# A change to a kernel

A Trainium2 kernel in Tile for eight cores. Each change is traced through the code before it is run; then its result is given, and at the end why.

## The inputs

From the reference program:

~~~python
D_MODEL = 1024
BATCH = 1
SEQ = 1024
DEPTH = 1
MIX_WIDTH = D_MODEL
DIFF_WIDTH = MIX_WIDTH // 2
RET_WIDTH = MIX_WIDTH - DIFF_WIDTH
N_DIFF_HEADS = 4
DIFF_V_DIM = DIFF_WIDTH // N_DIFF_HEADS
DIFF_QK_DIM = DIFF_V_DIM // 2
N_RET_HEADS = 4
RET_V_DIM = RET_WIDTH // N_RET_HEADS
RET_QK_DIM = RET_V_DIM // 2
DIFF_QK_COLS = N_DIFF_HEADS * 2 * DIFF_QK_DIM
RET_QK_COLS = N_RET_HEADS * RET_QK_DIM
SPLIT_SIZES = (DIFF_QK_COLS, DIFF_QK_COLS, DIFF_WIDTH, RET_QK_COLS, RET_QK_COLS, RET_WIDTH, RET_WIDTH)
SPLIT_POINTS = (512, 1024, 1536, 1792, 2048, 2560)
IN_COLS = 3072
ROPE_THETA = 500000.0
ROPE_FRACTION = 4
RET_THETA = 10000.0
Q_BLOCK = 128
RET_CHUNK = 128
N_KEYS = 128
N_EXPERTS = N_KEYS * N_KEYS
PEER_HEADS = 8
PEER_TOPK = 16
PEER_KEY_DIM = 256
PEER_TOKEN_BLOCK = 128
EPS = 1e-6
kernel_name = 'hybrid_diffattn_retnet_peer_encoder'
_drawn_inputs = setup_float32
def setup_float32(seed: int = 0) -> dict:
    key = jax.random.key(0)
    ks = jax.random.split(key, 16)
    f32 = jnp.float32
    nrm = jax.random.normal
    x = nrm(ks[0], (BATCH, SEQ, D_MODEL), f32)
    attn_norm_g = 1.0 + 0.02 * nrm(ks[1], (DEPTH, D_MODEL), f32)
    w_in = nrm(ks[2], (DEPTH, D_MODEL, IN_COLS), f32) * D_MODEL ** -0.5
    diff_lambda = 0.1 * nrm(ks[3], (DEPTH, 4, DIFF_QK_DIM), f32)
    diff_norm_g = 1.0 + 0.02 * nrm(ks[4], (DEPTH, DIFF_V_DIM), f32)
    gammas = 1.0 - jnp.exp2(-5.0 - jnp.arange(N_RET_HEADS, dtype=f32))
    base = jnp.log(-jnp.log(gammas))
    ret_log_decay = base[None, None, :] + 0.05 * nrm(ks[5], (DEPTH, 2, N_RET_HEADS), f32)
    ret_norm_g = 1.0 + 0.02 * nrm(ks[6], (DEPTH, N_RET_HEADS, RET_V_DIM), f32)
    w_out = nrm(ks[7], (DEPTH, MIX_WIDTH, D_MODEL), f32) * MIX_WIDTH ** -0.5
    ffn_norm_g = 1.0 + 0.02 * nrm(ks[8], (DEPTH, D_MODEL), f32)
    peer_w_query = nrm(ks[9], (DEPTH, D_MODEL, PEER_HEADS * PEER_KEY_DIM), f32) * D_MODEL ** -0.5
    peer_sub_keys = nrm(ks[10], (DEPTH, PEER_HEADS, 2, N_KEYS, PEER_KEY_DIM // 2), f32) * (PEER_KEY_DIM // 2) ** -0.5
    peer_u = nrm(ks[11], (DEPTH, N_EXPERTS, D_MODEL), f32) * D_MODEL ** -0.5
    peer_v = nrm(ks[12], (DEPTH, N_EXPERTS, D_MODEL), f32) * PEER_HEADS ** -0.5
    final_norm_g = 1.0 + 0.02 * nrm(ks[13], (D_MODEL,), f32)
    return {'x': x, 'attn_norm_g': attn_norm_g, 'w_in': w_in, 'diff_lambda': diff_lambda,
            'diff_norm_g': diff_norm_g, 'ret_log_decay': ret_log_decay, 'ret_norm_g': ret_norm_g,
            'w_out': w_out, 'ffn_norm_g': ffn_norm_g, 'peer_w_query': peer_w_query,
            'peer_sub_keys': peer_sub_keys, 'peer_u': peer_u, 'peer_v': peer_v,
            'final_norm_g': final_norm_g}
def setup_float32(seed=0):
    import zlib
    import numpy as np
    out = dict(_drawn_inputs(seed))
    spreads = {}
    factors = {'diff_lambda': 5.582,
     'diff_norm_g': 10.19,
     'ret_norm_g': 11.058,
     'ffn_norm_g': 7.558,
     'final_norm_g': 20.765}
    for name, (base, spread) in spreads.items():
        noise = np.random.default_rng([zlib.crc32(name.encode()), seed]).standard_normal(out[name].shape)
        drawn = base * np.exp(spread * noise) if base else spread * noise
        out[name] = __import__('jax').numpy.asarray(drawn.astype(out[name].dtype))
    for name, factor in factors.items():
        out[name] = (out[name] * factor).astype(out[name].dtype)
    return out
def setup_inputs():
    return {k: jnp.asarray(v).astype(jnp.bfloat16) for k, v in setup_float32(0).items()}
~~~

## The kernel

This version passes the check below. Parts that the changes do not touch are left out, as marked.

~~~python
import math
import ml_dtypes
import numpy as np
import concourse.bass as bass
from concourse import mybir
BF = mybir.dt.bfloat16
F32 = mybir.dt.float32
I32 = mybir.dt.int32
ALU = mybir.AluOpType
ACT = mybir.ActivationFunctionType
AX = mybir.AxisListType
RG = [list(range(8))]
PSUM = bass.MemoryType.PSUM
DRAM = bass.MemoryType.DRAM
EPS = 1e-6
PAIRS = [(a, b) for a in range(16) for b in range(16 // (a + 1))]
NPAIR = len(PAIRS)
NCH = 8
def input_shard_spec():
    e = (None, ("core_a", "core_b", "hbm"), None)
    return {"x": e, "peer_u": e, "peer_v": e}
def _tables():
    pos = np.arange(1024, dtype=np.float64)
    cos = np.ones((128, 1024))
    sin = np.zeros((128, 1024))
    perm = np.zeros((128, 128), np.float32)
    for base, half, inv in (
        (0, 8, 500000.0 ** (-np.arange(8) * 2.0 / 16)),
        (64, 32, 1.0 / (10000.0 ** np.linspace(0.0, 1.0, 32))),
    ):
        for i in range(half):
            ang = pos * np.float32(inv[i])
            for d in (base + i, base + half + i):
                cos[d] = np.cos(ang)
                sin[d] = np.sin(ang)
            perm[base + half + i, base + i] = -1.0
            perm[base + i, base + half + i] = 1.0
    core = np.zeros((8, 8), np.float32)
    for c in range(8):
        core[c, c // 2] = 1.0
        core[c, 4] = -512.0 * (c % 2)
    bf = ml_dtypes.bfloat16
    cs = np.concatenate([np.eye(128), perm, cos, sin], axis=1).astype(bf)
    row = np.concatenate([np.repeat(np.arange(128), 2), np.repeat(np.arange(16), 16)])[None].astype(bf)
    irow = np.array([list(range(128)) + [a * 16 + b for a, b in PAIRS]], np.int32)
    p = np.arange(128)
    bones = (p[:, None] // 8 == p[None] // 8).astype(np.float32)
    gsel = (np.arange(8)[:, None] == p[None] % 8).astype(bf)
    return cs, row, irow, core, bones, gsel
def kernel(tc, ins, outs):
    nc = tc.nc
    out = outs[0]
    V, S, P, T, Y = nc.vector, nc.scalar, nc.gpsimd, nc.tensor, nc.sync
    cs_np, row_np, irow_np, core_np, bones_np, gsel_np = _tables()
    cs_d = nc.inline_tensor(cs_np, name="cs_tab")
    row_d = nc.inline_tensor(row_np, name="row_tab")
    irow_d = nc.inline_tensor(irow_np, name="irow_tab")
    core_d = nc.inline_tensor(core_np, name="core_tab")
    bones_d = nc.inline_tensor(bones_np, name="bones_tab")
    gsel_d = nc.inline_tensor(gsel_np, name="gsel_tab")
    pid = nc.partition_id()
    head = pid // 2
    half = pid % 2
    w_in, x = ins["w_in"][0], ins["x"][0]
    MAN = {mybir.EngineType.PE, mybir.EngineType.DVE, mybir.EngineType.Activation}
    def after(inst, prev):
        tc.add_manual_dep(
            inst.ins, prev.ins.name, mybir.DependencyInfo(mybir.DependencyClass.Sync, mybir.DependencyReason.DATA), reason="gate"
        )
    def send(name, dst, src, kind, pat, **kw):
        with tc.collective(replica_groups=RG, shared_outs=[dst], sems=1, stream=name) as cc:
            n = cc.remote_dma_broadcast_einops(dst, src, remote_sem=cc.sems[0], **{kind: pat}, **kw)
            cc.wait_inc(cc.sems[0], n, acquire=[dst])
# ... lines 74 to 81 stand in the diff
        core = keep.tile([128, 8], F32, name="core")
        lnb = keep.tile([128, 1], F32, name="lnb")
        irow = keep.tile([128, 128 + NPAIR], I32, name="irow")
        row = keep.tile([128, 512], BF, name="row")
        bones = keep.tile([128, 128], F32, name="bones")
        gfs = keep.tile([128, 128], BF, name="gfs")
        utpool = tc.tile_pool(name="utpool", bufs=1, side="right")
        UT = utpool.__enter__().tile([128, 8, 2048], BF, name="UT")
        wq = [keep.tile([128, 8, 256], BF, name=f"wq{h}") for h in range(8)]
        skT = keep.tile([128, 16, 128], BF, name="skT")
        xown = keep.tile([128, 1024], BF, name="xown")
        xm = keep.tile([128, 1024], F32, name="xm")
        xnT = keep.tile([128, 8, 128], BF, name="xnT")
        st = keep.tile([128, 16], F32, name="st")
        V.memset(lnb[:], math.log(0.125))
        S.activation(st[:, 0:1], lnb[:], ACT.Exp)
        nh = keep.tile([128, 1], F32, name="nh")
        V.memset(nh[:], -0.5)
        def powr(y, v):
            P.tensor_tensor(y, v, nh[:], ALU.pow)
        with (
            tc.tile_pool(name="ph1", bufs=1) as p1,
            tc.tile_pool(name="ph1b", bufs=2) as p1b,
            tc.tile_pool(name="ustage", bufs=6) as ust,
        ):
            Y.dma_start(out=xown[:], in_=x[:, :])
            wqk = p1.tile([128, 8, 2, 128], BF, name="wqk")
            wv = p1.tile([128, 8, 320], BF, name="wv")
            def wload(dst, col, n):
                return Y.dma_start(out=dst, in_=w_in[:, bass.ds(col, n)].rearrange("(t p) c -> p t c", p=128))
            gat = p1.tile([128, 16], BF, name="gat")
            Y.dma_start(out=cs[:], in_=cs_d[:, 0:256])
            Y.dma_start(out=gat[:, 0:8], in_=ins["attn_norm_g"][0].rearrange("(t p) -> p t", p=128))
            wload(wqk[:, :, 1, 0:64], pid * 64 + 512, 64)
            wload(wqk[:, :, 1, 64:128], head * 64 + 1792, 64)
            wload(wqk[:, :, 0, 0:64], pid * 64, 64)
            wload(wqk[:, :, 0, 64:128], head * 64 + 1536, 64)
            cst = p1.tile([128, 2048], BF, name="cst")
            cosT, sinT = cst[:, 0:1024], cst[:, 1024:2048]
            Y.dma_start(out=cst[:], in_=cs_d[:, 256:2304])
            Y.dma_start(out=core[:], in_=core_d[bass.ds(pid, 1), :].partition_broadcast(128))
            ld = p1.tile([128, 8], BF, name="ld")
            lamp = p1.tile([128, 256], BF, name="lamp")
            Y.dma_start(out=ld[:], in_=ins["ret_log_decay"].rearrange("a d h -> a (d h)").partition_broadcast(128))
            Y.dma_start(out=lamp[:], in_=ins["diff_lambda"].rearrange("a d h -> a (d h)").partition_broadcast(128))
            with tc.manual_schedule(engines=MAN):
                gatf = p1.tile([128, 8], F32, name="gatf")
                V.tensor_copy(gatf[:], gat[:, 0:8])
                jk0 = p1b.tile([128, 512], BF, name="raw")
                jk1 = p1b.tile([128, 512], BF, name="u1")
                S.activation(jk0[:], xown[:, 0:512], ACT.Square, accum_out=st[:, 0:1])
                V.tensor_tensor_reduce(jk1[:], xown[:, 512:1024], xown[:, 512:1024], 1.0, 1024 * EPS, ALU.mult, ALU.add, st[:, 1:2])
                V.tensor_scalar(st[:, 2:3], st[:, 0:1], st[:, 1:2], 1.0 / 1024, ALU.add, ALU.mult)
                powr(st[:, 3:4], st[:, 2:3])
                h = p1.tile([128, 1024], BF, name="h")
                V.tensor_scalar(h[:], xown[:], st[:, 3:4], None, ALU.mult)
                ps = psm.tile([128, 8, 128], BF, name="sm")
                for k in range(8):
                    T.transpose(ps[:, k, :], h[:, k * 128 : (k + 1) * 128], ident)
                xT = p1.tile([128, 8, 128], BF, name="xT")
                V.tensor_tensor(xT[:, 0:5], ps[:, 0:5], gatf[:, 0:5, None].to_broadcast([128, 5, 128]), ALU.mult)
                for k in range(5, 8):
                    S.activation(xT[:, k], ps[:, k], ACT.Copy, scale=gatf[:, k : k + 1])
                hT = keep.tile([128, 8, 8, 128], BF, name="hT", tag="xe")
                send("h", hT[:].rearrange("p r k t -> p r (k t)"), xT[:].rearrange("p k t -> p (k t)"), "repeat", "R p f -> S p R f")
                W = 1408
                ldf = p1.tile([128, 8], F32, name="ldf")
                S.activation(ldf[:], ld[:], ACT.Exp)
                tmp8 = p1.tile([128, 2, 4], F32, name="tmp8")
                V.tensor_tensor(tmp8[:], ldf[:].rearrange("p (d h) -> p d h", d=2), core[:, None, 0:4].to_broadcast([128, 2, 4]), ALU.mult)
                lgs = p1.tile([128, 2], F32, name="lgs")
                V.reduce_sum(lgs[:], tmp8[:], axis=AX.X)
                V.tensor_scalar(lgs[:, 0:1], lgs[:, 0:1], -1.0, None, ALU.mult)
                delta_t = p1b.tile([128, 2048], F32, name="pt")
                e1_t = p1b.tile([128, 2048], F32, name="pt")
                delta, e1 = delta_t[:, 0:W], e1_t[:, 0:W]
                P.iota(delta, [[1, W]], base=-384, channel_multiplier=-1, allow_small_or_imprecise_dtypes=True)
                V.tensor_scalar(e1, delta, core[:, 4:5], lgs[:, 0:1], ALU.add, ALU.mult)
# ... lines 160 to 166 stand in the diff
                lam2 = p1.tile([128, 2], F32, name="lam2")
                V.reduce_sum(lam2[:], lprod[:], axis=AX.X)
                S.activation(lam2[:], lam2[:], ACT.Exp)
                nlam = p1.tile([128, 1], F32, name="nlam")
# ... lines 171 to 207 stand in the diff
                utiles.append(ut)
            wo = p1.tile([128, 8, 1024], BF, name="wo")
            for i in range(2):
                gdma(wo[:, i * 4 : i * 4 + 4], ins["w_out"][0][i * 512 : i * 512 + 512].rearrange("(t p) c -> p t c", p=128))
            gdma(gat[:, 8:9], ins["diff_norm_g"].rearrange("a v -> v a"))
            gdma(gat[:, 12:16], ins["ret_norm_g"][0].rearrange("h v -> v h"))
            gffb = p1.tile([128, 1024], BF, name="gffb")
            gdma(gffb[:], ins["ffn_norm_g"][0][None, :].partition_broadcast(128))
            gdma(irow[:], irow_d[:, :].partition_broadcast(128))
            gdma(row[:], row_d[:, :].partition_broadcast(128))
            gdma(bones[:], bones_d[:, :])
            gsl = p1.tile([8, 256], BF, name="gsl")
            gdma(gsl[:, 0:128], gsel_d[:, :])
            gdma(gsl[:, 128:256], ins["final_norm_g"].rearrange("(g n) -> g n", g=8))
            for hh in range(8):
                gdma(wq[hh][:], ins["peer_w_query"][0][:, hh * 256 : hh * 256 + 256].rearrange("(t p) c -> p t c", p=128))
            sk = p1.tile([128, 16, 128], BF, name="sk", tag="wqk")
            gdma(sk[:], ins["peer_sub_keys"][0].rearrange("h p n d -> n (h p) d"))
            for j in range(6, 16):
                ut = ust.tile([128, 1024], BF, name="ut")
                gdma(ut[:], u_in[j * 128 : (j + 1) * 128, :])
# ... lines 229 to 315 stand in the diff
            rv4 = rcv[:].rearrange("p (h m) f -> p h m f", m=2)
            mixt = p1.tile([128, 2048], BF, name="mixt", tag="cst")
            mix = mixt[:, 0:1024].rearrange("p (k t) -> p k t", k=8)
            mixT = mixt[:, 1024:2048].rearrange("p (k t) -> p k t", k=8)
            av = p1.tile([128, 4, 128], F32, name="av")
            ro = p1.tile([128, 4, 128], F32, name="ro")
            rstat = p1.tile([128, 4, 2], F32, name="rstat")
            vv = p1.tile([128, 8], F32, name="vv")
            rr = p1.tile([128, 8], F32, name="rr")
            ssa = p1.tile([128, 4], F32, name="ssa")
            xn = p1.tile([128, 1024], BF, name="xn", tag="h")
            nh4 = nh[:].to_broadcast([128, 4])
# ... lines 328 to 341 stand in the diff
                    V.bn_aggr(rstat[:, hh], bs[:])
                P.tensor_scalar(vv[:, 0:4], ssa[:], 1.0 / 128, EPS, ALU.mult, ALU.add)
                P.tensor_tensor(rr[:, 0:4], vv[:, 0:4], nh4, ALU.pow)
                V.tensor_scalar(vv[:, 4:8], rstat[:, :, 1], EPS, None, ALU.add)
                P.tensor_tensor(rr[:, 4:8], vv[:, 4:8], nh4, ALU.pow)
                for hh in range(4):
                    S.activation(mix[:, hh], av[:, hh], ACT.Copy, scale=rr[:, hh : hh + 1])
                ps = psm.tile([128, 4, 128], BF, name="sm")
                for k in range(4):
                    T.transpose(ps[:, k], mix[:, k], ident)
                for k in range(4):
                    S.activation(mixT[:, k], ps[:, k], ACT.Copy, scale=gmf[:, k : k + 1])
                for hh in range(4):
                    V.tensor_scalar(mix[:, 4 + hh], ro[:, hh], rstat[:, hh, 0:1], rr[:, 4 + hh : 5 + hh], ALU.subtract, ALU.mult)
                V.tensor_tensor(
                    mix[:, 4:8].rearrange("p h (m f) -> p h m f", m=2), mix[:, 4:8].rearrange("p h (m f) -> p h m f", m=2), rv4[:, :, :, 256:320], ALU.mult
                )
                psx = pbig.tile([128, 1024], F32, name="big")
                def wout(n, k):
                    T.matmul(psx[:, n * 512 : n * 512 + 512], lhsT=mixT[:, k], rhs=wo[:, k, n * 512 : n * 512 + 512], start=k == 0, stop=k == 7)
                ps = psm.tile([128, 4, 128], BF, name="sm")
# ... lines 363 to 368 stand in the diff
                for n in range(2):
                    for k in range(4, 8):
                        wout(n, k)
                    V.tensor_tensor(xm[:, n * 512 : n * 512 + 512], psx[:, n * 512 : n * 512 + 512], xown[:, n * 512 : n * 512 + 512], ALU.add)
                    if n == 0:
                        jk = p1b.tile([128, 512], BF, name="raw")
                        S.activation(jk[:], xm[:, 0:512], ACT.Square, accum_out=st[:, 4:5])
                jk = p1b.tile([128, 512], BF, name="u1")
# ... lines 377 to 383 stand in the diff
                for n in range(2):
                    ps = psm.tile([128, 4, 128], BF, name="sm")
                    for k in range(4):
                        T.transpose(ps[:, k], xn[:, (n * 4 + k) * 128 : (n * 4 + k + 1) * 128], ident)
                    (S.copy if n == 0 else V.tensor_copy)(xnT[:, n * 4 : n * 4 + 4], ps[:])
            xe = keep.tile([128, 8, 8, 128], BF, name="xe", tag="xe")
            send("x", xe[:].rearrange("p r k t -> p r (k t)"), xnT[:].rearrange("p k t -> p (k t)"), "repeat", "R p f -> S p R f")
            for g in range(2):
                ps = psm.tile([128, 8, 128], BF, name="sm")
                for k in range(8):
                    T.transpose(ps[:, k], sk[:, g * 8 + k], ident)
                S.copy(skT[:, g * 8 : g * 8 + 8], ps[:])
# ... lines 396 to 403 stand in the diff
        ):
            sE = p2.tile([128, 16, 128], F32, name="sE")
            for g in range(4):
                ps = psm.tile([128, 4, 128], F32, name="sm")
                for i in range(4):
                    hp = g * 4 + i
                    for k in range(8):
                        T.matmul(ps[:, i], lhsT=wq[hp // 2][:, k, hp % 2 * 128 : hp % 2 * 128 + 128], rhs=xnT[:, k], start=k == 0, stop=k == 7)
                qs = p2b.tile([128, 4, 128], BF, name="qs")
                S.copy(qs[:], ps[:])
                ps = psm.tile([128, 4, 128], F32, name="sm")
                for i in range(4):
                    T.matmul(ps[:, i], lhsT=qs[:, i], rhs=skT[:, g * 4 + i], start=True, stop=True)
                V.scalar_tensor_tensor(
                    sE[:, g * 4 : g * 4 + 4].bitcast(I32), ps[:].bitcast(I32), -128, lane[:, None, :].to_broadcast([128, 4, 128]), ALU.bitwise_and, ALU.bitwise_or
                )
            v16 = p2.tile([128, 8, 2, 16], F32, name="v16")
            for t in range(8):
                for p in range(2):
                    sx = p2b.tile([128, 128], F32, name="sx")
                    V.max(v16[:, t, p, 0:8], sE[:, t * 2 + p])
                    V.match_replace(sx[:], v16[:, t, p, 0:8], sE[:, t * 2 + p], -3e38)
                    V.max(v16[:, t, p, 8:16], sx[:])
            idx = p2.tile([128, 8, 2, 16], I32, name="idx")
            V.tensor_scalar(idx[:], v16[:].bitcast(I32), 127, None, ALU.bitwise_and)
            idxf = p2.tile([128, 8, 2, 16], BF, name="idxf")
            V.tensor_copy(idxf[:], idx[:])
            cand = p2.tile([128, 8, NPAIR], F32, name="cand")
            off = 0
            for a in range(5):
                nb = 16 // (a + 1)
                V.tensor_tensor(cand[:, :, off : off + nb], v16[:, :, 1, 0:nb], v16[:, :, 0, a : a + 1].to_broadcast([128, 8, nb]), ALU.add)
                off += nb
            V.tensor_tensor(
                cand[:, :, off : off + 6].rearrange("p h (a b) -> p h a b", b=2),
                v16[:, :, 1, None, 0:2].to_broadcast([128, 8, 3, 2]), v16[:, :, 0, 5:8, None].to_broadcast([128, 8, 3, 2]), ALU.add,
            )
            off += 6
            V.tensor_tensor(cand[:, :, off : off + 8], v16[:, :, 0, 8:16], v16[:, :, 1, 0:1].to_broadcast([128, 8, 8]), ALU.add)
            V.scalar_tensor_tensor(cand[:].bitcast(I32), cand[:].bitcast(I32), -256, code[:, None, :].to_broadcast([128, 8, NPAIR]), ALU.bitwise_and, ALU.bitwise_or)
            g16 = p2.tile([128, 8, 16], F32, name="g16")
            for t in range(8):
                cx = p2b.tile([128, NPAIR], F32, name="cx")
                V.max(g16[:, t, 0:8], cand[:, t])
                V.match_replace(cx[:], g16[:, t, 0:8], cand[:, t], -3e38)
                V.max(g16[:, t, 8:16], cx[:])
            sel = p2.tile([128, 3, 8, 16], BF, name="sel")
            ge = p2.tile([128, 8, 16], F32, name="ge")
            V.tensor_tensor(ge[:], g16[:], g16[:, :, 0:1].to_broadcast([128, 8, 16]), ALU.subtract)
            S.activation(ge[:], ge[:], ACT.Exp)
            gs = p2.tile([128, 8], F32, name="gs")
            V.reduce_sum(gs[:], ge[:], axis=AX.X)
            V.reciprocal(gs[:], gs[:])
            V.tensor_tensor(sel[:, 2], ge[:], gs[:, :, None].to_broadcast([128, 8, 16]), ALU.mult)
            ab = p2.tile([128, 2, 8, 16], I32, name="ab")
            V.tensor_scalar(ab[:, 0], g16[:].bitcast(I32), 0xF0, 4, ALU.bitwise_and, ALU.logical_shift_right)
            V.tensor_scalar(ab[:, 1], g16[:].bitcast(I32), 15, None, ALU.bitwise_and)
            abf = p2.tile([128, 2, 8, 16], BF, name="abf")
            V.tensor_copy(abf[:], ab[:])
            r16 = rep16.rearrange("p (a b) -> p a b", b=16)
            for p in range(2):
                oh = p2.tile([128, 8, 16, 16], BF, name="oh")
                V.tensor_tensor(oh[:], abf[:, p, :, None, :].to_broadcast([128, 8, 16, 16]), r16[:, None].to_broadcast([128, 8, 16, 16]), ALU.is_equal)
                V.tensor_tensor(oh[:], oh[:], idxf[:, :, p, :, None].to_broadcast([128, 8, 16, 16]), ALU.mult)
                w = 8
                while w > 1:
                    V.tensor_tensor(oh[:, :, 0:w], oh[:, :, 0:w], oh[:, :, w : 2 * w], ALU.add)
                    w //= 2
                V.tensor_tensor(sel[:, p], oh[:, :, 0], oh[:, :, 1], ALU.add)
            selT = p2.tile([128, 3, 128], BF, name="selT")
            ps = psm.tile([128, 3, 128], BF, name="sm")
            for a in range(3):
                T.transpose(ps[:, a], sel[:, a].rearrange("p h k -> p (h k)"), ident)
            V.tensor_copy(selT[:], ps[:])
            rep2v = rep2.rearrange("p (a b) -> p a b", b=2)
            grs = []
            for c in range(NCH):
                tok = slice(c * 16, c * 16 + 16)
                A = p2b.tile([128, 8, 128, 2], BF, name="A")
                B = p2b.tile([128, 8, 128, 2], BF, name="B")
                rb = rep2v[:, None].to_broadcast([128, 8, 128, 2])
                def tokb(a):
                    return selT[:, a, tok].rearrange("p (t u) -> p t u", u=2)[:, :, None, :].to_broadcast([128, 8, 128, 2])
                V.tensor_tensor(A[:], rb, tokb(0), ALU.is_equal)
                V.tensor_tensor(B[:], rb, tokb(1), ALU.is_equal)
                V.tensor_tensor(B[:], B[:], tokb(2), ALU.mult)
                Gs = p2b.tile([128, 128, 16], BF, name="Gs")
                for q in range(4):
                    ps = psm.tile([128, 4, 128], F32, name="sm")
                    for i in range(4):
                        t = q * 4 + i
                        T.matmul(ps[:, i], lhsT=B[:, t // 2, :, t % 2], rhs=A[:, t // 2, :, t % 2], start=True, stop=True)
                    S.copy(Gs[:, :, q * 4 : q * 4 + 4].rearrange("p i t -> p t i"), ps[:])
                Gr = keep.tile([128, 8, 256], BF, name=f"Gr{c}", tag=f"wq{c}")
                send(f"g{c % 2}", Gr[:], Gs[:].rearrange("p (s i) t -> p s (i t)", s=8), "rearrange", "R p S f -> S p R f")
                grs.append(Gr)
            H = p2.tile([128, 16, 8, 128], BF, name="H")
            gate2 = None
            for j in range(16):
                ps = pbig.tile([128, 1024], F32, name="big")
                for n in range(2):
                    for k in range(8):
                        mm = T.matmul(ps[:, n * 512 : n * 512 + 512], lhsT=UT[:, k, j * 128 : (j + 1) * 128], rhs=xe[:, n * 4 : n * 4 + 4, k, :], start=k == 0, stop=k == 7)
                        gate2 = gate2 or mm
                S.activation(H[:, j].rearrange("p r t -> p (r t)"), ps[:], ACT.Gelu)
# ... lines 509 to 511 left out
            after(Y.dma_start(out=xmd[:], in_=xm[:]), gate2)
            for j in range(0, 16, 2):
                after(Y.dma_start(out=vsb[:, j : j + 2], in_=v_in[:, j : j + 2]), gate2)
            utpool.__exit__(None, None, None)
            with (
                tc.tile_pool(name="ph3", bufs=1, side="right", reuse_waits="tile") as p3,
                tc.tile_pool(name="ph3b", bufs=2, side="right", reuse_waits="tile") as p3b,
            ):
                xms = p3.tile([128, 8, 128], F32, name="xms")
                Y.dma_start(out=xms[:], in_=xmd[:].rearrange("(c t) (g n) -> (t g) c n", c=8, g=8))
                for c in range(NCH):
                    Gr = grs[c]
                    GH = p3b.tile([128, 16, 8, 16], BF, name="GH")
                    V.tensor_tensor(GH[:], Gr[:].rearrange("p r (j t) -> p j r t", t=16), H[:, :, :, c * 16 : c * 16 + 16], ALU.mult)
                    ps = pbig.tile([128, 1024], F32, name="big")
                    for n in range(2):
                        for j in range(16):
                            T.matmul(ps[:, n * 512 : n * 512 + 512], lhsT=GH[:, j].rearrange("p r t -> p (r t)"), rhs=vsb[:, j, n * 512 : n * 512 + 512], start=j == 0, stop=j == 15)
                    yp = p3b.tile([128, 1024], BF, name="yp")
                    S.copy(yp[:, 0:512], ps[:, 0:512])
                    V.tensor_copy(yp[:, 512:1024], ps[:, 512:1024])
                    yr = p3b.tile([128, 8, 128], BF, name="yr")
                    send(f"y{c % 2}", yr[:], yp[:], "rearrange", "R (S p) (g n) -> S (p g) R n", sizes={"S": 8, "g": 8, "p": 16})
# ... lines 535 to 537 left out
                    V.tensor_reduce(z[:], yr[:].rearrange("p r n -> p n r"), AX.X, ALU.add)
                    V.tensor_tensor(z[:], z[:], xms[:, c], ALU.add)
                    S.activation(jk[:], z[:], ACT.Square, accum_out=sf[:, 0:1])
                    ps = psm.tile([128, 1], F32, name="sm")
                    T.matmul(ps[:], lhsT=bones[:], rhs=sf[:, 0:1], start=True, stop=True)
                    V.tensor_scalar(sf[:, 1:2], ps[:], 1.0 / 1024, EPS, ALU.mult, ALU.add)
                    powr(sf[:, 2:3], sf[:, 1:2])
                    fo = p3b.tile([128, 128], BF, name="fo")
                    V.scalar_tensor_tensor(fo[:], z[:], sf[:, 2:3], gfs[:], ALU.mult, ALU.mult)
                    fa = p3b.tile([128, 8, 128], BF, name="fa")
                    send(f"f{c % 2}", fa[:], fo[:], "repeat", "R p f -> S p R f")
                    Y.dma_start(out=out[0].rearrange("(r c t) (g n) -> c t g r n", c=8, t=16, g=8)[c].rearrange("t g r n -> (t g) r n"), in_=fa[:])
~~~

## The check

Each version is built for the chip and then run in the instruction-level simulator with its race detector on. The run must end, and the outputs must be finite and agree with the reference within bounds. A version can fail by a data race, a semaphore race, a deadlock, NaN or inf, wrong values, a read of memory that it has not written, or a refusal by the build. The simulator fills memory that was never written with NaN and refuses most reads of bytes that still belong to an earlier tile. Tile gives a tile its slot at its first write; tiles of one tag take their slots in the order in which the code first writes them, while other ready work may be reordered; a deadlock over slots is found when the kernel is built.

## Change 1, to the kernel above

~~~diff
--- before.py
+++ after.py
@@ -74,8 +74,8 @@
     with (
         tc.tile_pool(name="keep", bufs=1) as keep,
         tc.tile_pool(name="dram", bufs=1, space=DRAM) as dram,
-        tc.tile_pool(name="big", bufs=2, space=PSUM) as pbig,
-        tc.tile_pool(name="sm", bufs=4, space=PSUM) as psm,
+        tc.tile_pool(name="big", bufs=3, space=PSUM) as pbig,
+        tc.tile_pool(name="sm", bufs=2, space=PSUM) as psm,
     ):
         cs = keep.tile([128, 256], BF, name="cs")
         ident, perm = cs[:, 0:128], cs[:, 128:256]
@@ -160,7 +160,7 @@
                 V.tensor_scalar(delta, delta, core[:, 4:5], lgs[:, 1:2], ALU.add, ALU.mult)
                 V.tensor_tensor(e1, e1, delta, ALU.min)
                 D = p1.tile([128, W], BF, name="D")
-                S.activation(D[:], e1, ACT.Exp, bias=lnb[:])
+                wgate = S.activation(D[:], e1, ACT.Exp, bias=lnb[:])
                 lprod = p1.tile([128, 2, 64], F32, name="lprod")
                 lv = lamp[:].rearrange("p (i j d) -> p i j d", i=2, j=2)
                 V.tensor_tensor(lprod[:], lv[:, :, 0], lv[:, :, 1], ALU.mult)
@@ -171,37 +171,151 @@
                 V.tensor_tensor(nlam[:], lam2[:, 1:2], lam2[:, 0:1], ALU.subtract)
                 lam_init = 0.8 - 0.6 * math.exp(0.0)
                 V.tensor_scalar(nlam[:], nlam[:], -lam_init, None, ALU.add)
+            for dst, col, n in ((wv[:, :, 0:64], pid * 64 + 2560, 64), (wv[:, :, 64:192], head * 128 + 2048, 128), (wv[:, :, 192:320], head * 128 + 1024, 128)):
+                after(wload(dst, col, n), wgate)
             qd = p1.tile([65, 1024], BF, name="qd")
             kd = p1.tile([65, 1024], BF, name="kd")
             qr = p1.tile([128, 1024], BF, name="qr")
             kr = p1.tile([128, 1024], BF, name="kr")
-            V.memset(kd[64:65, :], 1.0)
-            gate = None
-            for w in (1, 0):
+            P.memset(kd[64:65, :], 1.0)
+            VV = p1.tile([128, 8, 324], BF, name="VV")
+            snd = p1.tile([128, 8, 320], BF, name="snd")
+            P.memset(VV[:, :, 320:321], 1.0)
+            nmx = p1.tile([128, 8], BF, name="nmx")
+            th = p1.tile([128, 8, 64], BF, name="th")
+            krh = p1.tile([128, 512], BF, name="krh")
+            Vrh = p1.tile([128, 4, 128], BF, name="Vrh")
+            rp = p1.tile([128, 4, 1024], BF, name="rp")
+            gates = []
+            bigw = {}
+            ub = {}
+            def proj(w, hf):
+                if hf == 0:
+                    bigw[w] = pbig.tile([128, 1024], F32, name="big")
+                ps = bigw[w][:, hf * 512 : hf * 512 + 512]
+                for k in range(8):
+                    gates.append(T.matmul(ps, lhsT=wqk[:, k, w], rhs=hT[:, hf * 4 : hf * 4 + 4, k, :], start=k == 0, stop=k == 7))
+                raw = p1b.tile([128, 512], BF, name="raw")
+                S.copy(raw[:], ps)
+                sl = slice(hf * 512, hf * 512 + 512)
+                u1 = p1b.tile([128, 512], BF, name="u1")
+                u2 = p1b.tile([128, 512], BF, name="u2")
+                V.tensor_tensor(u1[:], raw[:], cosT[:, sl], ALU.mult)
+                V.tensor_tensor(u2[:], raw[:], sinT[:, sl], ALU.mult)
+                ub[w, hf] = (u1, u2)
+            def rope(w, hf):
+                u1, u2 = ub[w, hf]
+                ps2 = psm.tile([128, 512], F32, name="sm")
+                T.matmul(ps2[:], lhsT=ident, rhs=u1[:], start=True, stop=False)
+                T.matmul(ps2[:], lhsT=perm, rhs=u2[:], start=False, stop=True)
+                sl = slice(hf * 512, hf * 512 + 512)
+                dd, rr = ((qd, qr), (kd, kr))[w]
+                S.copy(dd[0:64, sl], ps2[0:64, :])
+                S.copy(rr[64:128, sl], ps2[64:128, :])
+            def vproj(t):
+                ps = psm.tile([128, 320], F32, name="sm")
+                for k in range(8):
+                    T.matmul(ps[:], lhsT=hT[:, t, k, :], rhs=wv[:, k, :], start=k == 0, stop=k == 7)
+                S.copy(VV[:, t, 0:320], ps[:])
+            def rowmax(t):
+                ps = pbig.tile([128, 1024], F32, name="big")
+                for n in range(2):
+                    T.matmul(ps[:, n * 512 : n * 512 + 512], lhsT=qd[0:64, t * 128 : (t + 1) * 128], rhs=kd[0:64, n * 512 : n * 512 + 512], start=True, stop=True)
+                V.tensor_reduce(nmx[:, t : t + 1], ps[:], AX.X, ALU.max, negate=True)
+            def maxrow(hf):
+                psr = psm.tile([1, 512], F32, name="sm")
+                for t in range(4):
+                    T.matmul(psr[:, t * 128 : (t + 1) * 128], lhsT=nmx[:, hf * 4 + t : hf * 4 + t + 1], rhs=ident, start=True, stop=True)
+                S.copy(qd[64:65, hf * 512 : hf * 512 + 512], psr[:])
+            pts = []
+            def probs(hf, kk):
+                ps = pbig.tile([128, 1024], F32, name="big")
+                for n in range(2):
+                    kt = kk * 2 + n
+                    T.matmul(ps[:, n * 512 : n * 512 + 512], lhsT=kd[:, kt * 128 : (kt + 1) * 128], rhs=qd[:, hf * 512 : hf * 512 + 512], start=True, stop=True)
+                S.activation(pts[hf][:, 2 * kk : 2 * kk + 2].rearrange("p a b -> p (a b)"), ps[:], ACT.Exp, scale=0.125)
+            def pv(hf, tp):
+                ps = psm.tile([128, 2, 132], F32, name="sm")
+                for i in range(2):
+                    for kt in range(8):
+                        T.matmul(ps[:, i, 0:129], lhsT=pts[hf][:, kt, (tp * 2 + i) * 128 : (tp * 2 + i + 1) * 128], rhs=VV[:, kt, 192:321], start=kt == 0, stop=kt == 7)
+                rs = p1b.tile([128, 2], F32, name="rs")
+                V.reciprocal(rs[:], ps[:, :, 128])
+                q0 = hf * 4 + tp * 2
+                V.tensor_tensor(snd[:, q0 : q0 + 2, 0:128], ps[:, :, 0:128], rs[:, :, None].to_broadcast([128, 2, 128]), ALU.mult)
+            def rscore(kt):
+                ps = pbig.tile([128, 1024], F32, name="big")
+                for n in range(2):
+                    T.matmul(ps[:, n * 512 : n * 512 + 512], lhsT=krh[64:128, kt * 128 : (kt + 1) * 128], rhs=qr[64:128, n * 512 : n * 512 + 512], start=True, stop=True)
+                o = 384 - kt * 128
+                V.tensor_tensor(rp[:, kt], ps[:], D[:, o : o + 1024], ALU.mult)
+            def rpv(tq):
+                ps = psm.tile([128, 4, 128], F32, name="sm")
+                for i in range(4):
+                    t = tq * 4 + i
+                    for kt in range(4):
+                        T.matmul(ps[:, i], lhsT=rp[:, kt, t * 128 : (t + 1) * 128], rhs=Vrh[:, kt], start=kt == 0, stop=kt == 3)
+                S.copy(snd[:, tq * 4 : tq * 4 + 4, 128:256], ps[:])
+            with tc.manual_schedule(engines=MAN):
+                pw = pbig.tile([128, 1024], F32, name="big")
+                for i in range(10):
+                    T.matmul(pw[:, 0:512], lhsT=ident, rhs=cst[:, 0:512], start=True, stop=True)
+                proj(1, 0)
+                proj(1, 1)
+                rope(1, 0)
+                proj(0, 0)
+                rope(1, 1)
+                proj(0, 1)
+                rope(0, 0)
+                vproj(0)
+                rope(0, 1)
+                V.tensor_copy(krh[64:128, :], kr[64:128, bass.ds(half * 512, 512)])
                 for hf in range(2):
-                    sl = slice(hf * 512, hf * 512 + 512)
-                    ps = psm.tile([128, 512], F32, name="sm")
-                    for k in range(8):
-                        mm = T.matmul(ps[:], lhsT=wqk[:, k, w], rhs=hT[:, hf * 4 : hf * 4 + 4, k, :], start=k == 0, stop=k == 7)
-                        gate = gate or mm
-                    raw = p1b.tile([128, 512], BF, name="raw")
-                    S.copy(raw[:], ps[:])
-                    u1 = p1b.tile([128, 512], BF, name="u1")
-                    u2 = p1b.tile([128, 512], BF, name="u2")
-                    V.tensor_tensor(u1[:], raw[:], cosT[:, sl], ALU.mult)
-                    V.tensor_tensor(u2[:], raw[:], sinT[:, sl], ALU.mult)
-                    ps2 = psm.tile([128, 512], F32, name="sm")
-                    T.matmul(ps2[:], lhsT=ident, rhs=u1[:], start=True, stop=False)
-                    T.matmul(ps2[:], lhsT=perm, rhs=u2[:], start=False, stop=True)
-                    dd, rr = ((qd, qr), (kd, kr))[w]
-                    S.copy(dd[0:64, sl], ps2[0:64, :])
-                    V.tensor_copy(rr[64:128, sl], ps2[64:128, :])
+                    ptt = p1b.tile([128, 8, 512], BF, name="pt")
+                    pts.append(ptt)
+                rowmax(0)
+                rowmax(1)
+                vproj(1)
+                rowmax(2)
+                vproj(2)
+                rowmax(3)
+                vproj(3)
+                maxrow(0)
+                rowmax(4)
+                probs(0, 0)
+                vproj(4)
+                rowmax(5)
+                probs(0, 1)
+                vproj(5)
+                rowmax(6)
+                probs(0, 2)
+                vproj(6)
+                rowmax(7)
+                probs(0, 3)
+                vproj(7)
+                S.activation(th[:], VV[:, :, 0:64], ACT.Tanh, scale=0.5)
+                rscore(0)
+                V.tensor_copy(Vrh[:], VV[:, bass.ds(half * 4, 4), 64:192])
+                maxrow(1)
+                pv(0, 0)
+                probs(1, 0)
+                rscore(1)
+                probs(1, 1)
+                pv(0, 1)
+                probs(1, 2)
+                rscore(2)
+                probs(1, 3)
+                rscore(3)
+                V.scalar_tensor_tensor(snd[:, :, 256:320], th[:], 1.0, VV[:, :, 0:64], ALU.add, ALU.mult)
+                pv(1, 0)
+                rpv(0)
+                pv(1, 1)
+                rpv(1)
+            gate = gates[0]
             u_in = ins["peer_u"][0]
             utiles = []
             def gdma(out, in_):
                 after(Y.dma_start(out=out, in_=in_), gate)
-            for dst, col, n in ((wv[:, :, 0:64], pid * 64 + 2560, 64), (wv[:, :, 64:192], head * 128 + 2048, 128), (wv[:, :, 192:320], head * 128 + 1024, 128)):
-                after(wload(dst, col, n), gate)
             for j in range(6):
                 ut = ust.tile([128, 1024], BF, name="ut")
                 gdma(ut[:], u_in[j * 128 : (j + 1) * 128, :])
@@ -229,87 +343,12 @@
                 utiles.append(ut)
             lane, code = irow[:, 0:128], irow[:, 128:]
             rep2, rep16 = row[:, 0:256], row[:, 256:512]
-            VV = p1.tile([128, 8, 324], BF, name="VV")
-            snd = p1.tile([128, 8, 320], BF, name="snd")
-            V.memset(VV[:, :, 320:321], 1.0)
-            def vproj(t):
-                ps = psm.tile([128, 320], F32, name="sm")
-                for k in range(8):
-                    T.matmul(ps[:], lhsT=hT[:, t, k, :], rhs=wv[:, k, :], start=k == 0, stop=k == 7)
-                S.copy(VV[:, t, 0:320], ps[:])
-            nmx = p1.tile([128, 8], BF, name="nmx")
-            def rowmax(t):
-                ps = pbig.tile([128, 1024], F32, name="big")
-                for n in range(2):
-                    T.matmul(ps[:, n * 512 : n * 512 + 512], lhsT=qd[0:64, t * 128 : (t + 1) * 128], rhs=kd[0:64, n * 512 : n * 512 + 512], start=True, stop=True)
-                V.tensor_reduce(nmx[:, t : t + 1], ps[:], AX.X, ALU.max, negate=True)
-            def maxrow(hf):
-                psr = psm.tile([1, 512], F32, name="sm")
-                for t in range(4):
-                    T.matmul(psr[:, t * 128 : (t + 1) * 128], lhsT=nmx[:, hf * 4 + t : hf * 4 + t + 1], rhs=ident, start=True, stop=True)
-                V.tensor_copy(qd[64:65, hf * 512 : hf * 512 + 512], psr[:])
-            pts = []
-            def probs(hf, kk):
-                ps = pbig.tile([128, 1024], F32, name="big")
-                for n in range(2):
-                    kt = kk * 2 + n
-                    T.matmul(ps[:, n * 512 : n * 512 + 512], lhsT=kd[:, kt * 128 : (kt + 1) * 128], rhs=qd[:, hf * 512 : hf * 512 + 512], start=True, stop=True)
-                S.activation(pts[hf][:, 2 * kk : 2 * kk + 2].rearrange("p a b -> p (a b)"), ps[:], ACT.Exp, scale=0.125)
-            def pv(hf, tp):
-                ps = psm.tile([128, 2, 132], F32, name="sm")
-                for i in range(2):
-                    for kt in range(8):
-                        T.matmul(ps[:, i, 0:129], lhsT=pts[hf][:, kt, (tp * 2 + i) * 128 : (tp * 2 + i + 1) * 128], rhs=VV[:, kt, 192:321], start=kt == 0, stop=kt == 7)
-                rs = p1b.tile([128, 2], F32, name="rs")
-                V.reciprocal(rs[:], ps[:, :, 128])
-                q0 = hf * 4 + tp * 2
-                V.tensor_tensor(snd[:, q0 : q0 + 2, 0:128], ps[:, :, 0:128], rs[:, :, None].to_broadcast([128, 2, 128]), ALU.mult)
-            for hf in range(2):
-                ptt = p1b.tile([128, 8, 512], BF, name="pt")
-                pts.append(ptt)
-            for t in range(4):
-                rowmax(t)
-            maxrow(0)
-            for t in range(4):
-                probs(0, t)
-                rowmax(4 + t)
-            maxrow(1)
-            for t in range(4):
-                probs(1, t)
-            for t in range(8):
-                vproj(t)
-            th = p1.tile([128, 8, 64], BF, name="th")
-            S.activation(th[:], VV[:, :, 0:64], ACT.Tanh, scale=0.5)
-            V.scalar_tensor_tensor(snd[:, :, 256:320], th[:], 1.0, VV[:, :, 0:64], ALU.add, ALU.mult)
-            krh = p1.tile([128, 512], BF, name="krh")
-            Vrh = p1.tile([128, 4, 128], BF, name="Vrh")
-            V.tensor_copy(krh[64:128, :], kr[64:128, bass.ds(half * 512, 512)])
-            V.tensor_copy(Vrh[:], VV[:, bass.ds(half * 4, 4), 64:192])
-            rp = p1.tile([128, 4, 1024], BF, name="rp")
-            pv(0, 0)
-            pv(0, 1)
-            for kt in range(4):
-                for n in range(2):
-                    ps = psm.tile([128, 512], F32, name="sm")
-                    T.matmul(ps[:], lhsT=krh[64:128, kt * 128 : (kt + 1) * 128], rhs=qr[64:128, n * 512 : n * 512 + 512], start=True, stop=True)
-                    o = 384 - kt * 128 + n * 512
-                    V.tensor_tensor(rp[:, kt, n * 512 : n * 512 + 512], ps[:], D[:, o : o + 512], ALU.mult)
-            for tq in range(2):
-                ps = psm.tile([128, 4, 128], F32, name="sm")
-                for i in range(4):
-                    t = tq * 4 + i
-                    for kt in range(4):
-                        T.matmul(ps[:, i], lhsT=rp[:, kt, t * 128 : (t + 1) * 128], rhs=Vrh[:, kt], start=kt == 0, stop=kt == 3)
-                S.copy(snd[:, tq * 4 : tq * 4 + 4, 128:256], ps[:])
-            pv(1, 0)
-            pv(1, 1)
-            def utrans(j, eng):
-                ps = psm.tile([128, 8, 128], BF, name="sm")
-                for k in range(8):
-                    T.transpose(ps[:, k], utiles[j][:, k * 128 : (k + 1) * 128], ident)
-                (S.copy if eng is S else V.tensor_copy)(UT[:, :, j * 128 : (j + 1) * 128], ps[:])
-            for j in range(4):
-                utrans(j, S)
+            def utrans(js, eng):
+                ps = pbig.tile([128, 2, 8, 128], BF, name="big")
+                for i, j in enumerate(js):
+                    for k in range(8):
+                        T.transpose(ps[:, i, k], utiles[j][:, k * 128 : (k + 1) * 128], ident)
+                    (S.copy if eng is S else V.tensor_copy)(UT[:, :, j * 128 : (j + 1) * 128], ps[:, i])
             rcv = p1.tile([128, 8, 320], BF, name="rcv")
             send("a", rcv[:], snd[:], "rearrange", "R p S f -> S p R f")
             gmf = p1.tile([128, 8], F32, name="gmf")
@@ -328,14 +367,15 @@
             with tc.manual_schedule(engines=MAN):
                 V.tensor_scalar(gmf[:, 0:4], gat[:, 8:9].to_broadcast([128, 4]), 1.0 - lam_init, None, ALU.mult)
                 V.tensor_scalar(gmf[:, 4:8], gat[:, 12:16], 0.5, None, ALU.mult)
-                utrans(4, V)
-                utrans(5, S)
+                utrans([0], S)
+                utrans([1], V)
+                utrans([2], S)
                 V.scalar_tensor_tensor(av[:], rv4[:, :, 1, 0:128], nlam[:], rv4[:, :, 0, 0:128], ALU.mult, ALU.add)
                 for hh in range(4):
                     jk = p1b.tile([128, 512], BF, name="raw")
                     S.activation(jk[:, 0:128], av[:, hh], ACT.Square, accum_out=ssa[:, hh : hh + 1])
                 V.tensor_tensor(ro[:], rv4[:, :, 0, 128:256], rv4[:, :, 1, 128:256], ALU.add)
-                utrans(6, S)
+                utrans([3], S)
                 for hh in range(4):
                     bs = p1b.tile([128, 6], F32, name=f"bs{hh}", bufs=1)
                     V.bn_stats(bs[:], ro[:, hh])
@@ -363,6 +403,7 @@
                 for k in range(4):
                     T.transpose(ps[:, k], mix[:, 4 + k], ident)
                 V.tensor_tensor(mixT[:, 4:8], ps[:], gmf[:, 4:8, None].to_broadcast([128, 4, 128]), ALU.mult)
+                utrans([4, 5], S)
                 for n in range(2):
                     for k in range(4):
                         wout(n, k)
@@ -377,7 +418,7 @@
                 V.tensor_tensor_reduce(jk[:], xm[:, 512:1024], xm[:, 512:1024], 1.0, 1024 * EPS, ALU.mult, ALU.add, st[:, 5:6])
                 V.tensor_scalar(st[:, 6:7], st[:, 4:5], st[:, 5:6], 1.0 / 1024, ALU.add, ALU.mult)
                 powr(st[:, 7:8], st[:, 6:7])
-                utrans(7, S)
+                utrans([6], S)
                 for n in range(2):
                     sl = slice(n * 512, n * 512 + 512)
                     V.scalar_tensor_tensor(xn[:, sl], xm[:, sl], st[:, 7:8], gffb[:, sl], ALU.mult, ALU.mult)
@@ -396,8 +437,8 @@
             ps = psm.tile([128, 128], F32, name="sm")
             T.matmul(ps[:], lhsT=gsl[:, 0:128], rhs=gsl[:, 128:256], start=True, stop=True)
             S.copy(gfs[:], ps[:])
-            for j in range(8, 16):
-                utrans(j, S if j % 3 != 2 else V)
+            for j in range(7, 16):
+                utrans([j], S if j % 3 != 2 else V)
         with (
             tc.tile_pool(name="ph2", bufs=1, reuse_waits="tile") as p2,
             tc.tile_pool(name="ph2b", bufs=2, reuse_waits="tile") as p2b,
~~~

### Trace

1. The hunks in order.
   - Pools: `big` goes from 2 to 3 slots and `sm` from 4 to 2.
   - `wgate` names the Exp that writes `D`. The three `wv` loads now wait on it rather than on the first projection matmul.
   - The projection, rope, V, row-max, probability and retention work moves into one `manual_schedule` over PE, DVE and ACT. `proj` writes halves of a `big` tile, and `rscore` uses `big` in place of two `sm` tiles. Two memsets move to GpSimd and two PSUM copies to ACT. A dummy tile `pw` is added.
   - `gate = gates[0]`.
   - `utrans` takes a list and a `big` tile. Calls 0 to 3 move behind `send("a")`, and the later ones are renumbered.

2. PSUM size. A `big` tile is 1024 fp32 = 4096 B = 2 banks, so three take 6. Two `sm` tiles take 2, and 6 + 2 = 8 banks. Before it was 2·2 + 4 = 8. The new `[128, 2, 8, 128]` BF tile is 2·8·128·2 = 4096 B, equal to the others of its tag. The largest `sm` tiles, `[128,4,128]` F32 and `[128,8,128]` BF, are 2048 B. It fits exactly.

3. Can a fixed order over three engines lock on `big`? The first writes run pw, proj(1), proj(0), rowmax 0, 1, 2, 3, 4, probs(0,0), rowmax 5 and so on. It is enough that, for each tile n, tile n−3 is finished earlier in the code.
   - rowmax(0) takes pw's slot, and pw's last access is its tenth matmul.
   - rowmax(1) takes proj(1)'s slot, last read by the `raw` copy of proj(1,1). rowmax(2) takes proj(0)'s slot, last read in proj(0,1). Both are earlier in the code.
   - rowmax(3) follows the reduce of rowmax(0).
   - In the middle, probs(0,1) follows rowmax(4), probs(0,0) and rowmax(5), and rowmax(4)'s reduce is already queued on DVE.
   - Last, rscore(3) follows probs(1,2), rscore(2) and probs(1,3); probs(1,2)'s Exp is already queued on ACT.

   Every release lies earlier in the code, so no cycle forms.

4. The same question for `sm` with two slots. Each of rope, vproj, maxrow, pv and rpv writes its tile and queues all its readers before the next such call. After the block, the query loop alternates two `sm` tiles: `S.copy(qs[:], ps[:])` frees the first and the `scalar_tensor_tensor` frees the second. The tail's `bones` matmul needs one. No reader of an old tile depends on a tile two later.

5. `u1` and `u2` have two buffers and are now held across calls in `ub`. Writes go (1,0), (1,1), (0,0), (0,1). The third write needs rope(1,0), which is called before proj(0,0). The fourth needs rope(1,1), called before proj(0,1). PE, DVE and ACT all see that order, and `raw` dies inside `proj`. This closes.

6. `pt`: `delta_t` and `e1_t` hold both slots until the min and the `wgate` Exp, both in an earlier manual block. Each `ptt` is 8·512·2 = 8192 B, the size of 2048 fp32. The first writes are probs(0,0), then probs(1,0).

7. Is there a same-bank conflict inside a shared tile? `proj` writes columns 0:512 (bank 0) for hf 0 and 512:1024 (bank 1) for hf 1, so PE may fill bank 1 while ACT reads bank 0. `utrans([4, 5], S)` puts j=4 at bytes 0 to 2047 and j=5 at 2048 to 4095, again one bank each.
   Row tiles: `rscore` uses partitions 64:128 and `rowmax` 0:64. The Trainium skill's PSUM page says different row tiles must not access one bank at once. Live tiles have separate banks, and a reused slot waits for its reader, which itself waited for the earlier matmuls. No conflict.

8. Accumulation. `start=True` clears a whole bank's bits on the quadrants the matmul writes, per the same page. In `rope`, identity opens and permutation closes with no other group in the bank. In `pv` and `rpv` each group finishes before the next starts. Each `proj` half has its own bank. `pw` runs ten closed single matmuls and is never read; its operands `ident` and `cst` come from the loads of `cs` and `cst`. No partial sum is lost.

9. Data before first read.
   - `rowmax(0)` reads all 1024 columns of `kd[0:64]`, written by rope(1,0) and rope(1,1), and `qd` columns 0:128 from rope(0,0). rowmax(4) needs rope(0,1). All come earlier.
   - Row 64 of `kd` is the GpSimd memset and row 64 of `qd` is `maxrow`. maxrow(0) follows rowmax 0 to 3 and precedes probs(0,0); maxrow(1) follows rowmax(7) and precedes probs(1,0).
   - `krh` reads either half of `kr` after both key ropes.
   - `Vrh`, the tanh and pv(0,0) come after vproj(7). Column 320 of `VV` is the GpSimd memset, which Tile orders before `pv`.
   - pv(0,0) follows probs(0,3), and pv(1,0) follows probs(1,3). rpv(0) follows rscore(3) and the `Vrh` copy.

10. Does `snd` get every byte? Columns 0:128 come from pv with q0 = 0, 2, 4, 6; 128:256 from rpv(0) and rpv(1); 256:320 from the gated product. All are in the block, and `send("a")` follows.

11. `rscore` indices: o = 384 − kt·128. kt=0 gives 384:1408, exactly W = 1408; kt=2 gives 128:1152; kt=3 gives 0:1024. The old form added n·512 for each half, so the values match.

12. Operand legality. The GpSimd memsets touch SBUF only. `S.copy(qd[64:65, …], psr[:])` reads PSUM partition 0 and writes SBUF partition 64. The Trainium skill states no bar on differing start partitions for ACT, and the instruction has one input with separate operand addresses. The rope copies keep 64:128 on both sides. The DVE multiply in `rscore` has one PSUM input, `ps`; `D` is in SBUF, within the one-PSUM-input limit.

13. Loads. `wv` waits on `wgate`, which depends on neither `hT` nor `wv`, so vproj(0) stalls only until the loads land. The other loads wait on `gates[0]`, the first proj(1,0) matmul, the same one as before. `sk` (tag `wqk`) waits for proj(0,1), which precedes vproj(0) and needs no late load.

14. The `ustage` ring has 6 slots. ut 6 waits for utrans 0, which now sits in the second manual block, after `gmf`. `gmf` needs `gat`, loaded earlier in the code. utrans [0] to [5] use the first six tiles. utrans([6]) needs ut 6, freed by utrans 0 earlier in the same block. Could `send("a")` be stuck behind ut 6 on a queue? ut 6 waits on utrans 0, and utrans 0 does not read `rcv`. Calls [0], [1], [2], [3], [4,5], [6] and 7 to 15 cover all 16 columns of `UT`.

15. `big` in the second block: `psx` is declared before `utrans([4, 5])` but first written by `wout` after it, and a slot is taken at first write. The writes run 0, 1, 2, 3, [4,5], psx, [6]. psx can take the slot of 2, whose copy was queued earlier. can take a different slot from psx, and each is freed by earlier work. No cycle.

16. Cross-core: a peer's `x` data lands in the slot of `hT`. The peer sends only after receiving this core's `snd`, whose gated part depends on all eight vproj, and in PE order every proj precedes them. The reads of `hT` are therefore over.

17. No fault was found. The riskiest access is the new two-slot and three-slot reuse under a fixed three-engine order. It is closed by each helper queuing its reader, such as `V.tensor_reduce(nmx[:, t : t + 1], ps[:], …)`, before the third later `big` tile. The ACT copy from partition 0 to 64 is a smaller residue. The forecast is a pass.

Verdict before the run: it passes the check (chance of passing: 86 in 100).

### Result

The version passed the check.

## Why change 1 passed

A near version read memory that it had not written, or went out of bounds:

~~~text
concourse.bass_interp.WorkerFailure: Worker process crashed during simulation: 1 (exit code 1), 2 (exit code 1), 3 (exit code 1), 4 (exit code 1), 5 (exit code 1), 6 (exit code 1), 7 (exit code 1), 8 (exit code 1)
Worker 1 raised RuntimeError: Attempt to read data for sbuf tensor wv_151 (id: 29) accessed memory that's uninitialized
(The other workers' errors are in this exception's `raised`, and on stderr.)
~~~

From that version to this one:

~~~diff
--- before.py
+++ after.py
@@ -161,5 +161,5 @@
                 V.tensor_tensor(e1, e1, delta, ALU.min)
                 D = p1.tile([128, W], BF, name="D")
-                S.activation(D[:], e1, ACT.Exp, bias=lnb[:])
+                wgate = S.activation(D[:], e1, ACT.Exp, bias=lnb[:])
                 lprod = p1.tile([128, 2, 64], F32, name="lprod")
                 lv = lamp[:].rearrange("p (i j d) -> p i j d", i=2, j=2)
@@ -172,4 +172,6 @@
                 lam_init = 0.8 - 0.6 * math.exp(0.0)
                 V.tensor_scalar(nlam[:], nlam[:], -lam_init, None, ALU.add)
+            for dst, col, n in ((wv[:, :, 0:64], pid * 64 + 2560, 64), (wv[:, :, 64:192], head * 128 + 2048, 128), (wv[:, :, 192:320], head * 128 + 1024, 128)):
+                after(wload(dst, col, n), wgate)
             qd = p1.tile([65, 1024], BF, name="qd")
             kd = p1.tile([65, 1024], BF, name="kd")
@@ -315,6 +317,4 @@
             def gdma(out, in_):
                 after(Y.dma_start(out=out, in_=in_), gate)
-            for dst, col, n in ((wv[:, :, 0:64], pid * 64 + 2560, 64), (wv[:, :, 64:192], head * 128 + 2048, 128), (wv[:, :, 192:320], head * 128 + 1024, 128)):
-                after(wload(dst, col, n), gate)
             for j in range(6):
                 ut = ust.tile([128, 1024], BF, name="ut")
~~~

The place that could most easily have broken is the first read of `wv`. The change moves `vproj` into the early manual block, where `vproj(0)` runs `rhs=wv[:, k, :]`. In the near version the loop of three `after(wload(dst, col, n), gate)` loads still stood after that block, below `gdma`. Tile tracks dependencies in the order the code is written, so the matmul came before any write of `wv`. The simulator stopped with "Attempt to read data for sbuf tensor wv_151 (id: 29) accessed memory that's uninitialized"; the message names the tensor, and `vproj` is its only printed reader.

The passing version writes all three column ranges, 0:64, 64:192 and 192:320, before the block. Each load is gated through `after`, which at that place needs an instruction already created, so the gate becomes `wgate`, the `S.activation(D[:], e1, ACT.Exp, bias=lnb[:])` of the earlier block, which needs neither `hT` nor `wv`. The loads can therefore finish and `vproj(0)` waits for them. In the kernel before the change, `vproj` stood far below the loads, which protected the same read.

The rule, that a read depends only on writes traced before it, comes from the code order and the message.

The trace in hindsight. The forecast was right. Step 13 decided it: the `wv` loads wait on `wgate`, "which depends on neither `hT` nor `wv`", so the loads can land and vproj(0) stalls only until then. It did not say that the old place of the loads would have left `wv` unwritten, and step 17 ranked slot reuse as riskiest instead.

Step 15 recounts correctly: with "The writes run 0, 1, 2, 3, [4,5], psx, [6]", psx can take the slot of 2 and [6] that of 3. Two small slips changed nothing. Steps 14 and 15 call the block with `gmf` the second, but it is the third `manual_schedule` block in the code. Step 7's "a reused slot waits for its reader" does not cover `pw`, which has no reader; rowmax(0) is safe in that slot because it takes it after `pw`'s last access, its tenth matmul.

Step 12 left the ACT copy from partition 0 to 64 to the absence of a rule; the simulator accepted it, and a chip was not run.

To carry over. When a consumer is moved earlier in a Tile kernel, check that the loads of every tile it reads, and the instruction gating those loads, also stand before it in the code.
